# A change to a kernel

A Trainium2 kernel in raw Bass. Each change is traced through the code before it is run; then its result is given, and at the end why.

## The inputs

From the reference program:

~~~python
D_MODEL = 2048
BATCH = 1
SEQ = 512
DEPTH = 1
CHUNK = 64
Q_BLOCK = 128
ROPE_THETA = 10000.0
EPS = 1e-6
MIX_WIDTH = D_MODEL
HEAD_DIM = 128
A_WIDTH = MIX_WIDTH // 2
B_WIDTH = MIX_WIDTH - A_WIDTH
A_HEADS = A_WIDTH // HEAD_DIM
B_HEADS = B_WIDTH // HEAD_DIM
IDX_HEADS = 16
IDX_DIM = 64
TOPK_MAX = 256
SPLITS = (A_WIDTH, A_WIDTH, A_WIDTH, A_WIDTH, IDX_HEADS * IDX_DIM, IDX_DIM, IDX_HEADS,
          B_WIDTH, B_WIDTH, B_WIDTH, B_WIDTH)
N_IN = sum(SPLITS)
DEPTH_2 = 2
SB_HEADS = 8
SB_HEAD_DIM = 128
SB_WIDTH = SB_HEADS * SB_HEAD_DIM
POOL_WINDOWS = (2, 4, 8, 16)
POOL_GROUPS = len(POOL_WINDOWS)
POOL_WIDTH = D_MODEL - SB_WIDTH
POOL_GROUP_DIM = POOL_WIDTH // POOL_GROUPS
MIX_WIDTH_2 = SB_WIDTH + POOL_WIDTH
EVEN_IN = 4 * SB_WIDTH + 2 * POOL_WIDTH
BLOCK_Q = 128
RWKV_HEAD_DIM = 64
RWKV_HEADS = D_MODEL // RWKV_HEAD_DIM
DECAY_LORA = 96
ICLR_LORA = 96
GN_EPS = 64e-5
L2_EPS = 1e-12
LN_EPS = 1e-5
DEEPNORM_ALPHA = (2 * DEPTH_2) ** 0.25
def setup_inputs(seed=0):
    out = dict(first_inputs(seed))
    for name, value in second_inputs(seed + 1).items():
        if name != "x":
            out[name + "_2"] = value
    return out
def setup_inputs(seed=0):
    import zlib
    import numpy as np
    out = dict(_drawn_inputs(seed))
    spreads = {}
    factors = {'ada_b': 4.129,
     'norm_g': 8.0,
     'q_norm_g': 8.0,
     'k_norm_g': 8.0,
     'idx_k_norm_g': 8.0,
     'hgrn_lb_logits': 8.0,
     'hgrn_norm_g': 8.0,
     'ev_pool_scale_2': 4.14,
     'od_w1_2': 8.0,
     'od_w2_2': 8.0,
     'od_a0_2': 8.0,
     'od_k_k_2': 36.091,
     'od_k_a_2': 6.318,
     'od_gn_w_2': 6.85,
     'od_gn_b_2': 25.707}
    for name, (base, spread) in spreads.items():
        noise = np.random.default_rng([zlib.crc32(name.encode()), seed]).standard_normal(out[name].shape)
        drawn = base * np.exp(spread * noise) if base else spread * noise
        out[name] = jnp.asarray(drawn.astype(out[name].dtype))
    for name, factor in factors.items():
        out[name] = (out[name] * factor).astype(out[name].dtype)
    return out
~~~

## The kernel

This version passes the check below. Parts that the changes do not touch are left out, as marked.

~~~python
import math
from contextlib import ExitStack
import numpy as np
import concourse.bass as bass
from concourse import mybir
F32 = mybir.dt.float32
F32R = mybir.dt.float32r
I32 = mybir.dt.int32
ACT = mybir.ActivationFunctionType
ALU = mybir.AluOpType
AX = mybir.AxisListType
P = 128
SEQ = 512
D = 2048
KT = D // P
TB = SEQ // P
LORA = 96
KW_W = 256
SLOTS = 4
SKT = KT // SLOTS
GC = 512
# ... lines 22 to 31 left out
ALPHA = 4.0 ** 0.25
ATT_SCALE = HD ** -0.5
IDX_SCALE = IDX_DIM ** -0.5
# ... lines 35 to 40 left out
G_ATT = G_QI + 2
G_HG = G_ATT + HEADS
G_OUT1 = G_HG + HEADS
G_EVA = G_OUT1 + 4
G_POOL = G_EVA + HEADS
G_OUT2 = G_POOL + 4
G_LORA = G_OUT2 + 4
G_RW = G_LORA + 1
G_OUT3 = G_RW + 16
# ... lines 50 to 72 left out
CAUSAL = sum(ROW_W)
def wait(eng, sem, value):
    if not isinstance(value, int) or value > 0:
        eng.wait_ge(sem, value)
def tile(buf, i):
    return buf[:, bass.ds(i * SEQ, SEQ)]
def build(nc, xT, positions, cols_d, mats_d, causal_i_d, rows_d, band_d, wpool_d, lora_d, lora1_d, kw_d, ada_d, gate_d, w_d, out):
    ctx = ExitStack()
    with ctx:
        def sb(name, shape, dt=F32):
            return ctx.enter_context(nc.sbuf_tensor(name, shape, dt))
        def sem(name):
            return ctx.enter_context(nc.semaphore(name))
# ... lines 86 to 98 left out
        X = sb("X", [P, KT * SEQ])
# ... lines 100 to 102 left out
        TBL = sb("TBL", [P, CAUSAL + 4 * SEQ])
        COL = sb("COL", [P, NCOLS])
        MOD = sb("MOD", [P, 48])
# ... lines 106 to 110 left out
        SC = sb("SC", [P, 8])
        OMU = sb("OMU", [P, 6 * KT])
        GATE = [sb(f"GATE{r}", [P, SEQ]) for r in range(2)]
        PJ = ctx.enter_context(nc.psum_tensor("PJ", [P, 4, SEQ], F32))
        AB = ctx.enter_context(nc.psum_tensor("AB", [P, 4, SEQ], F32))
        def mat(name):
            i = MATS.index(name)
            return MAT[:, i * P:(i + 1) * P]
        def col(name, i=0):
            return COL[:, bass.ds(COLS[name] + i, 1)]
        def wk(i, n=1):
            return WK[:, i * SEQ:(i + n) * SEQ]
# ... lines 123 to 149 left out
        evac_a = sem("evac_a")
        evac_d = sem("evac_d")
        src_ready = sem("src_ready")
# ... lines 153 to 156 left out
        S = {}
        def s(name):
            if name not in S:
                S[name] = sem(name)
            return S[name]
# ... lines 162 to 169 left out
        def ada_pe(pe, cg, b, squares=False):
# ... lines 171 to 181 left out
                    nc.tensor.matmul(AB[:, 0, :], mat("mean2048"), wk(16 + kt % 2), start=kt == 0,
                                     stop=kt == KT - 1).then_inc(x_sq_used, 1)
# ... lines 184 to 186 left out
            nc.tensor.matmul(AB[0:1, 2 + b, :], SC[:, 3:4], ada_sum(b), start=False, stop=True).then_inc(row_sum, 1)
# ... lines 188 to 193 left out
        def ada_act(act, cg, b):
            act.wait_ge(row_sum, cg + 1)
            wait(act, row_used, cg - 1)
            nc.scalar.activation(ada_row(b), AB[0:1, 2 + b, :], ACT.Copy).then_inc(row_out, 1)
        def ada_dve(dve, cg, b):
            wait(dve, row_sum, cg - 1)
            for k in range(SLOTS):
# ... lines 201 to 206 left out
                else:
                    nc.vector.scalar_tensor_tensor(ada_sum(b), w, c, ada_sum(b), ALU.mult,
                                                   ALU.add).then_inc(ada_added, 1)
        def narrow(buf, w):
            return buf[:, 0:SKT * w].rearrange("p (j n) -> p j n", j=SKT)
        def pe_slot(pe, G, k, refill=None, tiles=4, bank=None, width=P, between=None):
# ... lines 213 to 218 left out
            for n, j in order:
# ... lines 220 to 225 left out
                first, last = k == 0 and j == 0, k == SLOTS - 1 and j == SKT - 1
# ... lines 227 to 233 left out
        def pe_group(pe, G, steps=None, refill=None, tiles=4, bank=None, ago=0, width=P, between=None):
            wait(pe, evac_a, G - ago)
# ... lines 236 to 242 left out
        def act_split(act, G, k, w=GC):
# ... lines 244 to 246 left out
            nc.scalar.activation(WH[k % 2][:, :, 0:w], narrow(RAW[k % 2], w), ACT.Copy).then_inc(wh_ready, 1)
        def dve_split(dve, G, k, w=GC):
            g = SLOTS * G + k
            wait(dve, wh_ready, g + 1)
# ... lines 251 to 257 stand in the diff
                at = COLS["mu"] + KT * m + SKT * k
                nc.vector.tensor_tensor(raw[:, :, (2 + m) * LORA:(3 + m) * LORA], raw[:, :, m * LORA:(m + 1) * LORA],
                                        COL[:, at:at + SKT].unsqueeze(2).to_broadcast([P, SKT, LORA]), ALU.mult)
# ... lines 261 to 266 stand in the diff
        def dve_kw_split(dve, G, k):
            dve_split(dve, G, k, KW_W)
# ... lines 269 to 277 stand in the diff
                if k < SLOTS - 1 and steps is not None:
                    steps(k)
            if not by_tile:
                wait(act, slot_done, SLOTS * (G + 1))
            evac()
# ... lines 283 to 295 stand in the diff
                if k < SLOTS - 1 and steps is not None:
                    steps(k)
            if not by_tile:
                wait(dve, slot_done, SLOTS * (G + 1))
            evac()
# ... lines 301 to 307 stand in the diff
        def act_refill(act, e, src, G, tiles=range(KT)):
            for kt in tiles:
                wait(act, src_ready, KT * e + kt + 1)
                if kt % SKT == 0:
                    wait(act, slot_done, SLOTS * (G - 1) + kt // SKT + 1)
                nc.scalar.activation(tile(XH, kt), src(kt), ACT.Copy).then_inc(xh_ready, 1)
        def dve_refill(dve, e, src, tiles=range(KT)):
            for kt in tiles:
                wait(dve, xh_ready, KT * e + kt + 1)
                nc.vector.tensor_tensor(tile(XL, kt), src(kt), tile(XH, kt).bitcast(F32),
                                        ALU.subtract).then_inc(xl_ready, 1)
        def evac_act_plain(n0, n1, scale0=1.0):
            def f():
                if scale0 != 1.0:
                    nc.scalar.activation(wk(0), PJ[:, 0, :], ACT.Copy, scale=scale0)
                    nc.scalar.activation(wk(1), PJ[:, 1, :], ACT.Copy).then_inc(evac_a, 1)
                else:
                    nc.scalar.activation(WK[:, n0 * SEQ:n1 * SEQ].rearrange("p (b n) -> p b n", n=SEQ),
                                         PJ[:, n0:n1, :], ACT.Copy).then_inc(evac_a, 1)
            return f
        def evac_dve_plain(n0, n1):
            def f():
                nc.vector.tensor_copy(WK[:, n0 * SEQ:n1 * SEQ].rearrange("p (b n) -> p b n", n=SEQ),
                                      PJ[:, n0:n1, :]).then_inc(evac_d, 1)
# ... lines 332 to 367 left out
        def att_act(act, h, k):
            if k == 0:
                wait(act, s("at_stat"), h + 1)
                nc.scalar.activation(wk(6, 2).rearrange("p (b n) -> p b n", n=SEQ), AB[:, 0:2, :], ACT.Sqrt,
                                     bias=SC[:, 0:1]).then_inc(s("at_sd"), 1)
# ... lines 373 to 379 left out
            elif k == 3:
                wait(act, s("at_pt_t"), h + 1)
                nc.scalar.activation(wk(13), AB[:, 0, :], ACT.Copy)
                nc.scalar.activation(wk(14)[:, P:SEQ], AB[:, 1, P:SEQ], ACT.Copy).then_inc(s("at_pt_a"), 1)
        def att_act_pre(act, h, G):
            nc.scalar.drain()
            nc.scalar.activation(wk(4, 2), wk(0, 2), ACT.Square).then_inc(s("at_sq"), 1)
# ... lines 387 to 389 left out
        def att_dve(dve, h, k):
# ... lines 391 to 399 left out
            elif k == 1:
# ... lines 401 to 408 left out
                nc.vector.tensor_tensor(wk(4, 2), wk(0, 2), wk(6, 2), ALU.add).then_inc(s("at_roped"), 1)
# ... lines 410 to 441 left out
        def gate_pool(pool, n, last=False):
            by_tile = lambda a: a.rearrange("p (j n) -> p j n", j=SKT)
# ... lines 444 to 481 left out
        def kw_act(act, k):
            if k == 0:
                wait(act, ix("stat"), 1)
                nc.scalar.activation(wk(6), AB[:, 0, :], ACT.Sqrt, bias=SC[:, 0:1]).then_inc(ix("sd"), 1)
        def kw_act_pre(act):
            nc.scalar.drain()
            nc.scalar.activation(wk(4), wk(0), ACT.Square).then_inc(ix("sq"), 1)
        def kw_dve(dve, k):
# ... lines 490 to 497 left out
            elif k == 1:
# ... lines 499 to 502 left out
                nc.vector.tensor_tensor(wk(9), wk(8), wk(6), ALU.add).then_inc(ix("key"), 1)
        def qi_pe(pe, u, k):
            if k == 0:
                wait(pe, evac_a, G_QI + u + 1)
# ... lines 507 to 525 left out
        def qi_act(act, u, k):
            if k == 1:
                for n in range(32):
# ... lines 529 to 531 left out
                    nc.scalar.activation(wk(13 + n % 2)[:, 0:ROW_W[b]], AB[:, n % 4, 0:ROW_W[b]], ACT.Relu,
                                         scale=IDX_SCALE).then_inc(ix("relu"), 1)
        def qi_dve(dve, u, k):
            if k == 0:
# ... lines 536 to 540 left out
                nc.vector.tensor_tensor(wk(0, 4), wk(0, 4), wk(4, 4), ALU.add).then_inc(ix("roped"), 1)
            elif k == 1:
                for n in range(32):
# ... lines 544 to 550 left out
                    else:
                        nc.vector.scalar_tensor_tensor(acc, r, w, acc, ALU.mult, ALU.add).then_inc(ix("acc"), 1)
# ... lines 553 to 592 left out
        def hg_act_pre(act, h, G):
# ... lines 594 to 600 left out
            nc.scalar.activation(wk(7), wk(6), ACT.Ln).then_inc(hg("logf"), 1)
        def hg_act_decays(act, h):
# ... lines 603 to 609 left out
            nc.scalar.activation(SMALL[:, 16:24], wk(8)[:, CH - 1:SEQ:CH], ACT.Exp).then_inc(hg("exps"), 1)
        def hg_dve_pre(dve, h):
            wait(dve, hg("sig"), h + 1)
            nc.vector.tensor_scalar(wk(6), wk(6), OMLB[:, bass.ds(h, 1)], LB[:, bass.ds(h, 1)], ALU.mult,
                                    ALU.add).then_inc(hg("forget"), 1)
            dve.drain()
            nc.vector.tensor_scalar(wk(1), wk(6), -1.0, 1.0, ALU.mult, ALU.add)
        def hg_dve_decays(dve, h):
# ... lines 618 to 630 left out
            nc.vector.tensor_tensor(chunked(wk(10)), b3[:, :, CH - 1:CH].to_broadcast([P, NCH, CH]), b3,
                                    ALU.subtract).then_inc(hg("sums"), 1)
# ... lines 633 to 645 left out
        def hg_pe(pe, h, k):
# ... lines 647 to 677 left out
            elif k == 4:
                wait(pe, hg("sq"), h + 1)
                nc.tensor.matmul(AB[:, 0, :], mat("mean128"), wk(11), start=True, stop=True).then_inc(hg("ms"), 1)
                gate_pe(pe, HEADS + h)
        def hg_act(act, h, k):
            if k == 0:
                hg_act_decays(act, h)
            elif k == 1:
                wait(act, hg("tok"), h + 1)
                nc.scalar.activation(wk(8), AB[:, 1, :], ACT.Copy).then_inc(hg("kl"), 1)
            elif k == 3:
                wait(act, hg("o"), h + 1)
                nc.scalar.activation(wk(10), AB[:, 3, :], ACT.Copy)
                nc.scalar.activation(wk(11), AB[:, 3, :], ACT.Square).then_inc(hg("sq"), 1)
            elif k == 4:
                wait(act, hg("ms"), h + 1)
                nc.scalar.activation(wk(12), AB[:, 0, :], ACT.Sqrt, bias=SC[:, 0:1]).then_inc(hg("sd"), 1)
        def hg_dve(dve, h, k):
# ... lines 696 to 713 left out
            elif k == 2:
# ... lines 715 to 719 left out
                for c in range(NCH - 1):
                    nc.vector.scalar_tensor_tensor(ST(c + 1), ST(c), SMALL[:, 16 + c:17 + c],
                                                   AB[:, c // 4, (c % 4) * P:(c % 4 + 1) * P], ALU.mult, ALU.add)
                    dve.drain()
                nc.vector.drain().then_inc(hg("state"), 1)
            elif k == 4:
                wait(dve, hg("sd"), h + 1)
                nc.vector.reciprocal(wk(12), wk(12))
                dve.drain()
                nc.vector.scalar_tensor_tensor(wk(10), wk(10), col("hg"), wk(12), ALU.mult, ALU.mult)
                dve.drain()
                gate_dve(dve, HEADS + h)
# ... lines 732 to 742 stand in the diff
            def f():
                wait(act, s("res_added"), g)
                for j in (2, 3):
                    scale = MOD[:, bass.ds(32 + n + j, 1)] if gate else 1.0
                    m = nc.scalar.activation(wk(14 + j), bank[:, j, :], ACT.Copy, scale=scale)
                m.then_inc(evac_a, 1)
            return f
        def out_dve(dve, g, n, kind, bank, G):
            def f():
                if kind == 3:
                    wait(dve, x_back, 64)
                else:
                    wait(dve, s("res_in"), 16 * g + 16)
                for j in range(4):
                    if j == 2:
                        wait(dve, evac_a, G + 1)
                    y = bank[:, j, :] if j < 2 else wk(14 + j)
                    x = tile(X, n + j)
                    if kind == 1:
                        if j < 2:
                            m = nc.vector.scalar_tensor_tensor(x, y, MOD[:, bass.ds(32 + n + j, 1)], wk(j), ALU.mult,
                                                               ALU.add)
                        else:
                            m = nc.vector.tensor_tensor(x, y, wk(j), ALU.add)
                    else:
                        m = nc.vector.scalar_tensor_tensor(x, x if kind == 3 else wk(j), ALPHA, y, ALU.mult, ALU.add)
                    if j == 1:
                        m.then_inc(evac_d, 1)
                if kind == 1:
# ... lines 772 to 789 stand in the diff
            if j == 3:
                m.then_inc(s("ln_mean"), 1)
        def ln_ms_pe(pe, l, j):
            pe.wait_ge(s("ln_sq"), KT * l + EARLY + j + 1)
# ... lines 794 to 802 stand in the diff
                ln_off_pe(pe, l, 1)
# ... lines 804 to 811 stand in the diff
            if kt == 0:
# ... lines 813 to 838 stand in the diff
                    nc.scalar.activation(tile(XH, kt), tile(X, kt), ACT.Identity, scale=col("ln_g", kt),
                                         bias=col("ln_b", kt)).then_inc(xh_ready, 1)
                else:
# ... lines 842 to 862 stand in the diff
                else:
                    dve.wait_ge(slot_done, SLOTS * (G + 1))
# ... lines 865 to 906 stand in the diff
        PK = lambda i, kb: WK[:, i * SEQ + COL_O[kb]:i * SEQ + COL_O[kb] + COL_W[kb]]
        BASE = 2 * HEADS
        def sb_act_pre(act, h, G):
# ... lines 910 to 912 left out
        def sb_pe(pe, h, k):
# ... lines 914 to 916 left out
            elif k == 1:
# ... lines 918 to 943 left out
        def sb_act(act, h, k):
            if k == 1:
# ... lines 946 to 953 left out
                nc.scalar.activation(a, a, ACT.Ln, bias=SC[:, 3:4]).then_inc(sk("log"), 1)
            elif k == 2:
                wait(act, sk("arg"), h + 1)
                nc.scalar.activation(WK[:, 7 * SEQ:7 * SEQ + CAUSAL], WK[:, 4 * SEQ:4 * SEQ + CAUSAL],
                                     ACT.Exp).then_inc(sk("w"), 1)
# ... lines 959 to 1001 left out
        def pool_pe(pe, g, k):
            if k == 0:
                wait(pe, evac_a, G_POOL + 1 + g)
# ... lines 1005 to 1027 left out
        def pool_act(act, g, k):
            if k == 0:
                wait(act, pk("u_t"), g + 1)
                nc.scalar.activation(wk(4), AB[:, 0, :], ACT.Copy).then_inc(pk("u_a"), 1)
            elif k == 1:
                wait(act, pk("pooled"), g + 1)
                nc.scalar.activation(blocks4(wk(6, 2)), AB[:, 2:4, :], ACT.Copy).then_inc(pk("copied"), 1)
# ... lines 1035 to 1048 left out
        def mix_act(act, e, k, G):
            for kt in range(SKT * k, SKT * (k + 1)):
                wait(act, xl_ready, KT * e + kt - 7)
                nc.scalar.activation(wk(4 + kt % 8), tile(X, kt), ACT.Identity, bias=ZERO,
                                     scale=OMU[:, bass.ds(KT * (e - 3) + kt, 1)]).then_inc(s("mix_scaled"), 1)
            act_refill(act, e, lambda kt: wk(4 + kt % 8), G, range(SKT * k, SKT * (k + 1)))
        def mix_dve(dve, e, k):
            for kt in range(SKT * k, SKT * (k + 1)):
                mixed = wk(4 + kt % 8)[:, 1:SEQ]
                wait(dve, s("mix_scaled"), KT * (e - 5) + kt + 1)
                nc.vector.scalar_tensor_tensor(mixed, tile(X, kt)[:, 0:SEQ - 1], col("mu", KT * (e - 3) + kt),
                                               mixed, ALU.mult, ALU.add).then_inc(src_ready, 1)
# ... lines 1061 to 1063 left out
        def lora_act(act):
            nc.scalar.activation(blocks4(wk(12, 2))[0:LORA], AB[0:LORA, 2:4, :], ACT.Copy).then_inc(evac_a, 1)
        def lora_dve(dve):
            dve.wait_ge(evac_a, G_LORA + 1)
# ... lines 1068 to 1071 left out
        def rw_act(act, n, bank):
            def f():
                wait(act, s("rk_stored"), 16 * n)
                nc.scalar.activation(blocks4(wk(0, 2)), bank[:, 0:2, :], ACT.Copy).then_inc(evac_a, 1)
# ... lines 1076 to 1189 left out
        def pe_lora(pe, q):
# ... lines 1191 to 1193 left out
            nc.tensor.matmul(bank(3), LW2(q)[:, P:2 * P], TA[0:LORA, :], start=True, stop=True).then_inc(wv("lora"), 1)
        def pe_ss(pe, q):
            pe.wait_ge(wv("kksq"), q + 1)
            nc.tensor.matmul(bank(SUM_BANK(q)), mat("ones64"), ws(T_NORM), start=True, stop=True).then_inc(wv("ss"), 1)
# ... lines 1198 to 1385 left out
        def act_token(act, q, i):
            dst, b = ((T_DT, 5), (T_KT, 1), (T_VT, 5), (T_ET, 1))[i]
            act.wait_ge(wv("tok"), 4 * q + i + 1)
            A(ws(kept(q) + dst), bank(b), ACT.Copy).then_inc(wv("tok_sb"), 1)
        def act_r1(act, q):
            act.wait_ge(wv("r1"), q + 1)
            A(ws(kept(q) + T_R1), bank(1), ACT.Copy, scale=-1.0).then_inc(wv("tok_sb"), 1)
        def act_level(act, v, l):
            act.wait_ge(wv("w"), 2 * v + l + 1)
            A(ws(T_W), bank(4), ACT.Copy).then_inc(wv("w_sb"), 1)
# ... lines 1396 to 1402 left out
        def act_oa(act, t):
            act.wait_ge(wv("oa"), t + 1)
            wait(act, wv("done"), t - 1)
            A(by_parity(ws(T_O(t))), banks(2)[:, :, 0:SEQ // 2].rearrange("p b (m n) -> p b m n", n=CH),
              ACT.Copy).then_inc(wv("oa_sb"), 1)
        def act_out_square(act, t):
            act.wait_ge(wv("o"), t + 1)
            A(ws(T_O2), ws(T_O(t)), ACT.Square).then_inc(wv("osq"), 1)
        def act_out_norm(act, t):
# ... lines 1412 to 1414 left out
            A(ws(T_O2), ws(T_O2), ACT.Exp, scale=-0.5).then_inc(wv("ors"), 1)
# ... lines 1416 to 1451 left out
        def dve_sums(dve, q):
            dve.wait_ge(wv("sig"), q + 1)
            nc.vector.tensor_tensor_scan(ws(T_B), RSET, ws(T_LOGW), 0.0, ALU.mult, ALU.add).then_inc(wv("sums"), 1)
        def dve_sums_before(dve, q):
            dve.drain()
            V(ws(T_BP), ws(T_B), ws(T_LOGW), ALU.subtract).then_inc(wv("sums"), 1)
# ... lines 1458 to 1514 left out
        def dve_hop(dve, t, c):
            dve.wait_ge(wv("hop"), 7 * t + c)
            STT(state(c + 1), bank(6 + c % 2)[:, 0:CH], DEC(t)[:, c:c + 1], ws(T_GG)[:, c * CH:(c + 1) * CH],
                ALU.mult, ALU.add).then_inc(wv("st"), 1)
        def dve_out(dve, t):
            dve.wait_ge(wv("hop"), 7 * t + 7)
            dve.wait_ge(wv("oa_sb"), t + 1)
            V(ws(T_O(t))[:, CH:], ws(T_O(t))[:, CH:], bank(0)[:, CH:], ALU.add).then_inc(wv("o"), 1)
# ... lines 1523 to 1575 left out
        def _(sp):
# ... lines 1577 to 1617 left out
            sp.wait_ge(wl_ready, SLOTS * G_OUT3 - 1)
# ... lines 1619 to 1621 left out
            sp.wait_ge(wl_ready, SLOTS * G_OUT3)
            sp.wait_ge(slot_done, SLOTS * G_OUT3)
# ... lines 1624 to 1634 left out
            def w_load_last(k):
                wait(sp, wl_ready, SLOTS * G_OUT3 + k - 1)
                sp.dma_start(RAW[k % 2][:, :], w_d[G_OUT3 - G_QI - 1, k]).then_inc(raw_in[k % 2], 16)
# ... lines 1638 to 1652 left out
        def _(pool):
# ... lines 1654 to 1659 left out
            gate_pool(pool, KT - 1, last=True)
            pool.dma_start(BAND, band_d).then_inc(side_in[1], 16)
            pool.wait_ge(s("mix_done"), 2 * HEADS)
            for g in range(4):
                wait(pool, s("res_added"), g)
                src = xT.rearrange("(k p) n -> p k n", p=P)
                pool.dma_start(blocks4(wk(0, 4)), src[:, 4 * g:4 * g + 4, :]).then_inc(s("res_in"), 16)
                pool.wait_ge(s("res_added"), g + 1)
# ... lines 1668 to 1671 left out
                pool.dma_start(WP, wpool_d[g]).then_inc(pk("w_in"), 16)
            pool.wait_ge(s("mix_done"), PBASE + 4)
            pool.wait_ge(s("res_stored"), 64)
            for g in range(4):
# ... lines 1676 to 1682 stand in the diff
                               blocks4(X[:, 4 * g * SEQ:4 * (g + 1) * SEQ])).then_inc(s("res_stored"), 16)
            pool.dma_start(RSET, rows_d[:, 0:SEQ]).then_inc(s("reset_in"), 16)
            for n in range(16):
                m, g = n // 4, n % 4
                pool.wait_ge(evac_a, G_RW + n + 1)
# ... lines 1688 to 1690 left out
            pool.wait_ge(wl_ready, SLOTS * G_OUT3)
            pool.wait_ge(slot_done, SLOTS * G_OUT3)
            nc.gpsimd.memset(YT(0), 0.0)
            nc.gpsimd.memset(ws(T_F, 2), 0.0)
            nc.gpsimd.memset(ws(T_N5, 2), 0.0)
# ... lines 1696 to 1702 stand in the diff
            pe.wait_ge(ones_set, 1)
            for cg in range(6):
                if cg == 1:
                    pe.wait_ge(consts_in, 48)
# ... lines 1707 to 1720 left out
            def pe_out(G0, refill, steps=None):
                pe_group(pe, G0, refill=refill, bank=PJ, ago=1, steps=steps)
                pe_group(pe, G0 + 1, bank=AB, ago=1)
                with pe.Fori(1, 2) as i:
                    pe_group(pe, G0 + 2 * i, bank=PJ, ago=1)
                    pe_group(pe, G0 + 2 * i + 1, bank=AB, ago=1)
# ... lines 1727 to 1733 stand in the diff
                for j in ((0, 1), (2, 3, 4), (), (), ())[k]:
                    hg_pe(pe, HEADS - 1, j)
            pe_out(G_OUT1, 1, last_hg_pe)
            pe_group(pe, G_EVA, refill=2)
# ... lines 1738 to 1744 left out
            pe_out_ln(G_OUT2, 3, 0)
            pe_group(pe, G_LORA, refill=4, bank=AB, ago=1, width=LORA)
            with pe.Fori(0, 3) as m:
                for g in range(4):
                    pe_group(pe, G_RW + 4 * m + g, refill=5 + m if g == 0 else None, bank=(PJ, AB)[g % 2], ago=1)
# ... lines 1750 to 1752 left out
            pe.wait_ge(evac_a, G_OUT3)
            pe.wait_ge(evac_d, G_OUT3)
# ... lines 1755 to 1758 left out
        def _(act):
# ... lines 1760 to 1762 left out
            for kt in range(KT):
# ... lines 1764 to 1766 left out
                nc.scalar.activation(wk(16 + kt % 2), tile(X, kt), ACT.Square).then_inc(x_sq, 1)
# ... lines 1768 to 1774 left out
            nc.scalar.activation(wk(16), AB[:, 0, :], ACT.Sqrt, bias=SC[:, 0:1]).then_inc(x_sd, 1)
# ... lines 1776 to 1788 left out
            act_group(act, G_ATT, evac_act_plain(0, 2), steps=lambda k: qi_act(act, 1, k),
                      pre=lambda: att_act_pre(act, 0, G_ATT))
            with act.Fori(1, HEADS) as h:
                act_group(act, G_ATT + h, evac_act_plain(0, 2), steps=lambda k: att_act(act, h - 1, k),
                          pre=lambda: att_act_pre(act, h, G_ATT + h))
            act_group(act, G_HG, evac_act_plain(0, 2), steps=lambda k: att_act(act, HEADS - 1, k),
                      pre=lambda: hg_act_pre(act, 0, G_HG))
            with act.Fori(1, HEADS) as h:
                act_group(act, G_HG + h, evac_act_plain(0, 2), steps=lambda k: hg_act(act, h - 1, k),
                          pre=lambda: hg_act_pre(act, h, G_HG + h))
# ... lines 1799 to 1804 left out
            def act_out(G0, done, gate, next_split=act_split):
# ... lines 1806 to 1808 left out
                for j, bank in enumerate((PJ, AB)):
                    act_group(act, G0 + 2 + j, out_act(act, done + 2 + j, 8 + 4 * j, gate, bank),
                              next_split=next_split if j else act_split)
# ... lines 1812 to 1814 left out
            act_group(act, G_EVA, evac_act_plain(0, 2, ATT_SCALE), pre=lambda: sb_act_pre(act, 0, G_EVA))
            with act.Fori(1, HEADS) as h:
                act_group(act, G_EVA + h, evac_act_plain(0, 2, ATT_SCALE), steps=lambda k: sb_act(act, h - 1, k),
                          pre=lambda: sb_act_pre(act, h, G_EVA + h))
            act_group(act, G_POOL, evac_act_plain(0, 2), steps=lambda k: sb_act(act, HEADS - 1, k),
                      pre=lambda: pool_act_pre(act, 0, G_POOL))
            with act.Fori(1, 4) as g:
                act_group(act, G_POOL + g, evac_act_plain(0, 2), steps=lambda k: pool_act(act, g - 1, k),
                          pre=lambda: pool_act_pre(act, g, G_POOL + g))
            for k in range(5):
# ... lines 1825 to 1836 stand in the diff
                for g in range(4):
                    act_group(act, G_RW + 4 * m + g, rw_act(act, 4 * m + g, (PJ, AB)[g % 2]),
                              steps=(lambda k: k < SLOTS and mix_act(act, 6 + m, k, G_RW + 4 * m + 4)) if g == 3
                              else None)
            for g in range(4):
                act_group(act, G_RW + 12 + g, rw_act(act, 12 + g, (PJ, AB)[g % 2]), last=g == 3,
                          steps=(lambda k: first_act(act, k)) if g == 3 else None)
            def last_refill_act(tiles):
                for kt in tiles:
                    act.wait_ge(wv("done"), kt + 1)
                    nc.scalar.activation(tile(XH, kt), wk(kt), ACT.Copy).then_inc(xh_ready, 1)
# ... lines 1848 to 1853 left out
            act_split(act, G_OUT3, 0)
            act.wait_ge(wv("done"), PAIRS - 2)
            last_refill_act(range(10))
            act.wait_ge(wv("done"), PAIRS - 1)
            last_refill_act(range(10, PAIRS - 1))
            act_out_square(act, PAIRS - 1)
            act_out_norm(act, PAIRS - 1)
# ... lines 1861 to 1868 stand in the diff
        def _(dve):
            nc.vector.memset(SC[:, 0:1], RMS_EPS)
            nc.vector.memset(SC[:, 1:2], LN_EPS)
            nc.vector.memset(SC[:, 2:3], GN_EPS)
            nc.vector.memset(SC[:, 3:4], 1.0).then_inc(ones_set, 1)
            nc.vector.memset(SC[:, 4:5], 0.5 * 20 * math.log(2))
            nc.vector.memset(SC[:, 5:6], 0.0)
            nc.vector.memset(SC[:, 6:7], 1e-30)
            dve.wait_ge(cols_in, 16)
            nc.vector.tensor_scalar(OMU[:, :], COL[:, COLS["mu"]:COLS["mu"] + 6 * KT], -1.0, 1.0, ALU.mult, ALU.add)
# ... lines 1879 to 1930 left out
            for k in range(SLOTS):
                tiles = range(SKT * k, SKT * (k + 1))
                for kt in tiles:
                    nc.vector.tensor_scalar(tile(X, kt), tile(X, kt), MOD[:, 16 + kt:17 + kt], MOD[:, kt:kt + 1],
                                            ALU.mult, ALU.add).then_inc(src_ready, 1)
# ... lines 1936 to 1947 left out
            dve_group(dve, G_HG, evac_dve_plain(2, 4), steps=lambda k: att_dve(dve, HEADS - 1, k),
                      pre=lambda: hg_dve_pre(dve, 0))
            with dve.Fori(1, HEADS) as h:
                dve_group(dve, G_HG + h, evac_dve_plain(2, 4), steps=lambda k: hg_dve(dve, h - 1, k),
                          pre=lambda: hg_dve_pre(dve, h))
            dve.drain().then_inc(src_ready, KT - 1)
# ... lines 1954 to 1959 left out
            def dve_out(G0, done, kind, next_split=dve_split):
# ... lines 1961 to 1964 left out
                for j, bank in enumerate((PJ, AB)):
                    G = G0 + 2 + j
                    dve_group(dve, G, out_dve(dve, done + 2 + j, 8 + 4 * j, kind, bank, G),
                              next_split=next_split if j else dve_split)
            dve.drain().then_inc(src_ready, 1)
            dve_refill(dve, 1, lambda kt: tile(X, kt), range(KT - SKT, KT))
            dve_out(G_OUT1, 0, 1)
            dve.drain().then_inc(src_ready, KT)
            dve_refill(dve, 2, lambda kt: tile(X, kt))
            dve_group(dve, G_EVA, evac_dve_plain(2, 4))
            with dve.Fori(1, HEADS) as h:
                dve_group(dve, G_EVA + h, evac_dve_plain(2, 4), steps=lambda k: sb_dve(dve, h - 1, k))
            dve_group(dve, G_POOL, evac_dve_plain(2, 4), steps=lambda k: sb_dve(dve, HEADS - 1, k))
            with dve.Fori(1, 4) as g:
                dve_group(dve, G_POOL + g, evac_dve_plain(2, 4), steps=lambda k: pool_dve(dve, g - 1, k))
            for k in range(5):
                pool_dve(dve, 3, k)
            dve.drain().then_inc(src_ready, KT)
            dve_refill(dve, 3, lambda kt: tile(X, kt))
# ... lines 1984 to 1995 stand in the diff
                              steps=(lambda k: k < SLOTS and mix_dve(dve, 6 + m, k)) if g == 3 else None)
            nc.vector.tensor_scalar(OMKA, COL[:, COLS["k_a"]:COLS["k_a"] + KT], -1.0, 1.0, ALU.mult, ALU.add)
            dve.drain()
            dve.wait_ge(s("reset_in"), 16)
            for g in range(4):
                dve_group(dve, G_RW + 12 + g, rw_dve(dve, 12 + g, (PJ, AB)[g % 2]), last=g == 3,
# ... lines 2002 to 2004 left out
            dve_split(dve, G_OUT3, 0)
            dve.drain()
            dve_refill(dve, 9, lambda kt: wk(kt), range(4))
            nc.vector.memset(SUM, 0.0)
            wv_dve(dve, PAIRS)
            dve.drain()
            dve_refill(dve, 9, lambda kt: wk(kt), range(4, 8))
# ... lines 2012 to 2020 stand in the diff
    k, m = i[:, None], i[None, :]
    same64 = (k // 64 == m // 64)
    f = {
        "ident": k == m, "mean128": np.full((P, P), 1 / 128), "mean64": same64 / 64, "ones64": same64 * 1.0,
        "mean2048": np.full((P, P), 1 / D),
# ... lines 2026 to 2122 left out
~~~

## The check

Each version is built for the chip and then run in the instruction-level simulator with its race detector on. The run must end, and the outputs must be finite and agree with the reference within bounds. A version can fail by a data race, a semaphore race, a deadlock, NaN or inf, wrong values, a read of memory that it has not written, or a refusal by the build. The simulator fills memory that was never written with NaN and refuses most reads of bytes that still belong to an earlier tile. The race detector takes semaphore waits and drains, with what follows from them, as order. Queue order serves between TensorE's matmuls and transposes, except in the row-tile case below; on another engine it does not order a compute instruction's write after an earlier compute instruction's read, whatever the distance. It also counts as data races, when nothing orders them, two engines on one PSUM bank and 32-partition quadrant, reads included; two matmuls from different row tiles of one tiling mode into one bank and quadrant; and two Pool instructions in which different Q7 cores both read or both write the same 16 partitions, the cores being counted from each operand's start partition. A wait on an engine's compute instruction covers its earlier compute instructions. Most reads of SBUF or PSUM bytes last written under another tensor's name are refused, padding included.

## Change 1, to the kernel above

~~~diff
--- before.py
+++ after.py
@@ -251,7 +251,7 @@
             nc.vector.tensor_tensor(WL[k % 2][:, :, 0:w], narrow(RAW[k % 2], w),
                                     WH[k % 2][:, :, 0:w].bitcast(F32), ALU.subtract).then_inc(wl_ready, 1)
         s("lora_scaled")
-        def dve_lora_split(dve, G, k):
+        def dve_lora_scale(dve, G, k):
             raw = narrow(RAW[k % 2], 4 * LORA)
             wait(dve, raw_in[k % 2], 16 * (2 * G + k // 2 + 1))
             for m in range(2):
@@ -261,6 +261,8 @@
             dve.drain()
             nc.vector.tensor_tensor(raw[:, :, 0:2 * LORA], raw[:, :, 0:2 * LORA], raw[:, :, 2 * LORA:4 * LORA],
                                     ALU.subtract).then_inc(s("lora_scaled"), 1)
+        def dve_lora_split(dve, G, k):
+            dve_lora_scale(dve, G, k)
             dve_split(dve, G, k, 4 * LORA)
         def act_kw_split(act, G, k):
             act_split(act, G, k, KW_W)
@@ -269,9 +271,10 @@
         def act_lora_split(act, G, k):
             act.wait_ge(s("lora_scaled"), k + 1)
             act_split(act, G, k, 4 * LORA)
-        def act_group(act, G, evac, steps=None, pre=None, last=False, split=act_split, next_split=act_split, by_tile=False):
+        def act_group(act, G, evac, steps=None, pre=None, last=False, split=act_split, next_split=act_split, by_tile=False,
+                      ahead=2):
             for k in range(SLOTS):
-                if 0 < k < SLOTS - 1:
+                if ahead - 1 <= k < SLOTS - 1:
                     split(act, G, k + 1)
                 elif k and not last:
                     next_split(act, G + 1, 0)
@@ -283,13 +286,14 @@
             if steps is not None:
                 steps(3)
                 steps(4)
-            if not last:
+            if not last and not by_tile:
                 next_split(act, G + 1, 1)
             if pre is not None:
                 pre()
-        def dve_group(dve, G, evac, steps=None, pre=None, last=False, split=dve_split, next_split=dve_split, by_tile=False):
+        def dve_group(dve, G, evac, steps=None, pre=None, last=False, split=dve_split, next_split=dve_split, by_tile=False,
+                      ahead=2):
             for k in range(SLOTS):
-                if 0 < k < SLOTS - 1:
+                if ahead - 1 <= k < SLOTS - 1:
                     split(dve, G, k + 1)
                 elif k and not last:
                     next_split(dve, G + 1, 0)
@@ -301,7 +305,7 @@
             if steps is not None:
                 steps(3)
                 steps(4)
-            if not last:
+            if not last and not by_tile:
                 next_split(dve, G + 1, 1)
             if pre is not None:
                 pre()
@@ -732,11 +736,10 @@
                 nc.vector.tensor_tensor(tile(X, HEADS + h), wk(10), wk(5), ALU.mult).then_inc(s("mix_done"), 1)
         SUM, SHIFT = TBL[:, 0:SEQ], TBL[:, SEQ:2 * SEQ]
         SQR = [TBL[:, (2 + i) * SEQ:(3 + i) * SEQ] for i in range(2)]
-        SUMQ, OFF = TBL[:, 4 * SEQ:5 * SEQ], TBL[:, 5 * SEQ:6 * SEQ]
+        SUMQ, ESQ = TBL[:, 4 * SEQ:5 * SEQ], TBL[:, 5 * SEQ:6 * SEQ]
         RSTD = SUM
         EARLY = KT - 4
-        OFF_DVE = 4
-        POOL_STEPS = EARLY - 1 + KT - OFF_DVE
+        AHEAD = 5
         for name in ("in", "added", "stored"):
             s("res_" + name)
         def out_act(act, g, n, gate, bank):
@@ -772,18 +775,20 @@
                     dve.drain().then_inc(s("res_added"), 1)
                 else:
                     dve.drain().then_inc(s("res_added"), 1)
-                    for j in range(4):
-                        nc.vector.tensor_tensor(SUM, SUM, tile(X, n + j), ALU.add)
-                        dve.drain()
-                    if n == EARLY - 4:
-                        dve.drain().then_inc(s("ln_sum"), 1)
+                    if n == 0:
+                        for j in range(4):
+                            m = nc.vector.tensor_tensor(SUM, SUM, tile(X, j), ALU.add)
+                            dve.drain()
+                        m.then_inc(s("ln_sum"), 1)
             return f
         for name in ("sum", "mean", "shift", "tile", "xc", "sq", "added", "ms", "sd", "scaled", "out"):
             s("ln_" + name)
-        def ln_mean_pe(pe, l, k):
-            if k == 0:
+        def ln_mean_pe(pe, l, g, k):
+            if g == 1 and k == 0:
                 pe.wait_ge(s("ln_sum"), l + 1)
                 nc.tensor.matmul(PJ[:, 0, :], mat("mean2048"), SUM, start=True, stop=True).then_inc(s("ln_mean"), 1)
+            elif g == 1 and k == 3:
+                pe.wait_ge(s("ln_shift"), 2 * l + 1)
         def ln_off_pe(pe, l, j):
             pe.wait_ge(s("ln_xc"), KT * l + EARLY + j + 1)
             m = nc.tensor.matmul(PJ[:, 1, :], mat("mean2048"), tile(X, EARLY + j), start=j == 0, stop=j == 3)
@@ -794,9 +799,10 @@
             nc.tensor.matmul(PJ[:, 2, :], mat("mean2048"), SQR[j % 2], start=False, stop=j == 3
                              ).then_inc(s("ln_ms"), 1)
         def ln_between_pe(pe, l, n):
-            if n == 1:
-                pe.wait_ge(s("ln_added"), POOL_STEPS * l + EARLY - 1)
+            if n == 0:
+                pe.wait_ge(s("ln_added"), (EARLY - 1) * (l + 1))
                 nc.tensor.matmul(PJ[:, 2, :], mat("mean2048"), SUMQ, start=True, stop=False)
+            elif n == 1:
                 ln_off_pe(pe, l, 0)
             elif n == 2:
                 ln_ms_pe(pe, l, 0)
@@ -804,8 +810,8 @@
                 ln_ms_pe(pe, l, 1)
         def ln_last_pe(pe, l):
             ln_off_pe(pe, l, 2)
+            ln_off_pe(pe, l, 3)
             ln_ms_pe(pe, l, 2)
-            ln_off_pe(pe, l, 3)
             ln_ms_pe(pe, l, 3)
         def ln_square_act(act, l, kt):
             act.wait_ge(s("ln_xc"), KT * l + kt + 1)
@@ -813,26 +819,28 @@
                 nc.scalar.activation(SUMQ, tile(X, 0), ACT.Square).then_inc(s("ln_sq"), 1)
                 return
             if kt < EARLY + 2:
-                wait(act, s("ln_added"), POOL_STEPS * l + kt - 2)
+                wait(act, s("ln_added"), (EARLY - 1) * l + kt - 2)
             else:
                 act.wait_ge(s("ln_ms"), 4 * l + kt - EARLY - 1)
             nc.scalar.activation(SQR[kt % 2], tile(X, kt), ACT.Square).then_inc(s("ln_sq"), 1)
-        def ln_steps_act(act, l, k):
-            if k == 1:
+        def ln_steps_act(act, l, g, k):
+            if g == 1 and k == 1:
                 act.wait_ge(s("ln_mean"), 2 * l + 1)
-                nc.scalar.activation(SHIFT, PJ[:, 0, :], ACT.Copy, scale=D / (P * EARLY)).then_inc(s("ln_shift"), 1)
-            if k in (1, 2):
-                for kt in range(EARLY // 2 * (k - 1), EARLY // 2 * k):
+                nc.scalar.activation(SHIFT, PJ[:, 0, :], ACT.Copy, scale=D / (P * 4)).then_inc(s("ln_shift"), 1)
+            if g and k == 2:
+                for kt in range(4 * g - 4, 4 * g):
                     ln_square_act(act, l, kt)
         def ln_last_act(act, l):
             for kt in range(EARLY, KT):
                 ln_square_act(act, l, kt)
+            nc.scalar.activation(SC[:, 7:8], SC[:, 3:4], ACT.Ln)
             act.wait_ge(s("ln_mean"), 2 * l + 2)
-            nc.scalar.activation(OFF, PJ[:, 1, :], ACT.Copy).then_inc(s("ln_shift"), 1)
-            nc.scalar.activation(SHIFT, PJ[:, 1, :], ACT.Square).then_inc(evac_a, 1)
+            nc.scalar.activation(ESQ, PJ[:, 1, :], ACT.Square).then_inc(evac_a, 1)
         def ln_act(act, l):
             act.wait_ge(s("ln_sd"), 2 * l + 1)
-            nc.scalar.activation(RSTD, RSTD, ACT.Sqrt, bias=SC[:, 1:2]).then_inc(s("ln_sd"), 1)
+            nc.scalar.activation(RSTD, RSTD, ACT.Ln, bias=SC[:, 1:2])
+            act.drain()
+            nc.scalar.activation(RSTD, RSTD, ACT.Exp, scale=-0.5).then_inc(s("ln_sd"), 1)
             for kt in range(KT):
                 if l == 0:
                     act.wait_ge(src_ready, KT * 4 + kt + 1)
@@ -842,21 +850,29 @@
                     act.wait_ge(s("ln_scaled"), kt + 1)
                 nc.scalar.activation(tile(X, kt), tile(X, kt), ACT.Identity, scale=col("ln_g", KT * l + kt),
                                      bias=col("ln_b", KT * l + kt)).then_inc(s("ln_out"), 1)
-        def ln_steps_dve(dve, l, k):
-            if k not in (1, 2):
-                return
-            if k == 1:
+                if l == 0 and kt == 1:
+                    act_lora_split(act, G_LORA, 1)
+                elif l == 0 and kt == 8:
+                    act_lora_split(act, G_LORA, 2)
+        def ln_steps_dve(dve, l, g, k):
+            if g and k == 1:
                 dve.wait_ge(s("ln_shift"), 2 * l + 1)
-            for kt in range(EARLY // 2 * (k - 1), EARLY // 2 * k):
-                nc.vector.tensor_tensor(tile(X, kt), tile(X, kt), SHIFT, ALU.subtract).then_inc(s("ln_xc"), 1)
-            if k == 2:
-                if l == 0:
-                    dve.wait_ge(s("res_in"), 16 * 8)
-                for j in range(4):
-                    x = tile(X, EARLY + j)
-                    nc.vector.scalar_tensor_tensor(x, x if l else wk(j), ALPHA, SHIFT, ALU.mult, ALU.subtract)
-                dve.drain()
+                for kt in range(4 * g - 4, 4 * g):
+                    nc.vector.tensor_tensor(tile(X, kt), tile(X, kt), SHIFT, ALU.subtract).then_inc(s("ln_xc"), 1)
+                if g == 3:
+                    if l == 0:
+                        dve.wait_ge(s("res_in"), 16 * 8)
+                    for j in range(4):
+                        x = tile(X, EARLY + j)
+                        nc.vector.scalar_tensor_tensor(x, x if l else wk(j), ALPHA, SHIFT, ALU.mult, ALU.subtract)
+            elif g and k == 2:
+                for kt in range(max(1, 4 * g - 4), 4 * g):
+                    dve.wait_ge(s("ln_sq"), KT * l + kt + 1)
+                    nc.vector.tensor_tensor(SUMQ, SUMQ, SQR[kt % 2], ALU.add).then_inc(s("ln_added"), 1)
+                    dve.drain()
         def ln_last_dve(dve, l, G):
+            if l == 0:
+                dve_lora_scale(dve, G_LORA, 1)
             for j in range(4):
                 if j < 3:
                     dve.wait_ge(s("ln_tile"), 3 * l + j + 1)
@@ -865,42 +881,33 @@
                 x = tile(X, EARLY + j)
                 nc.vector.tensor_tensor(x, x, AB[:, j, :], ALU.add).then_inc(s("ln_xc"), 1)
             dve.drain().then_inc(evac_d, 1)
+        def ln_off_dve(kt):
+            return nc.vector.tensor_tensor(tile(X, kt), tile(X, kt), PJ[:, 1, :], ALU.subtract)
         def ln_dve(dve, l):
-            dve.wait_ge(s("ln_shift"), 2 * l + 2)
-            nc.vector.tensor_tensor(tile(X, 0), tile(X, 0), OFF, ALU.subtract).then_inc(s("res_added"), 1)
+            dve.wait_ge(evac_a, (G_OUT3 if l else G_OUT2) + 4)
             dve.wait_ge(s("ln_ms"), 4 * l + 4)
-            dve.wait_ge(evac_a, (G_OUT3 if l else G_OUT2) + 4)
-            nc.vector.tensor_tensor(RSTD, PJ[:, 2, :], SHIFT, ALU.subtract).then_inc(s("ln_sd"), 1)
-            for kt in range(1, OFF_DVE):
-                nc.vector.tensor_tensor(tile(X, kt), tile(X, kt), OFF, ALU.subtract)
+            nc.vector.tensor_tensor(RSTD, PJ[:, 2, :], ESQ, ALU.subtract).then_inc(s("ln_sd"), 1)
+            for kt in range(AHEAD):
+                m = ln_off_dve(kt)
+            m.then_inc(s("res_added"), 1)
             dve.wait_ge(s("ln_sd"), 2 * l + 2)
-            nc.vector.reciprocal(RSTD, RSTD)
-            dve.drain()
             for kt in range(KT):
-                if kt >= OFF_DVE:
-                    dve.wait_ge(s("ln_added"), POOL_STEPS * l + EARLY + kt - OFF_DVE)
                 m = nc.vector.tensor_tensor(tile(X, kt), tile(X, kt), RSTD, ALU.mult)
-                if l:
-                    m.then_inc(s("ln_scaled"), 1)
-                    continue
-                m.then_inc(src_ready, 1)
-                if kt > 1:
+                m.then_inc(s("ln_scaled") if l else src_ready, 1)
+                if kt + AHEAD < KT:
+                    ln_off_dve(kt + AHEAD)
+                if l == 0 and kt > 1:
                     ln_split_dve(dve, kt - 2)
+                if l == 0 and kt == 4:
+                    dve_split(dve, G_LORA, 1, 4 * LORA)
+                elif l == 0 and kt == 10:
+                    dve_lora_split(dve, G_LORA, 2)
             if l == 0:
                 for kt in range(KT - 2, KT):
                     ln_split_dve(dve, kt)
         def ln_split_dve(dve, kt):
             dve.wait_ge(s("ln_out"), kt + 1)
             dve_refill(dve, 4, lambda kt: tile(X, kt), range(kt, kt + 1))
-        def ln_pool(pool, l):
-            for kt in range(1, EARLY):
-                pool.wait_ge(s("ln_sq"), KT * l + kt + 1)
-                if kt > 1:
-                    pool.drain()
-                nc.gpsimd.tensor_tensor(SUMQ, SUMQ, SQR[kt % 2], ALU.add).then_inc(s("ln_added"), 1)
-            pool.wait_ge(s("ln_shift"), 2 * l + 2)
-            for kt in range(OFF_DVE, KT):
-                nc.gpsimd.tensor_tensor(tile(X, kt), tile(X, kt), OFF, ALU.subtract).then_inc(s("ln_added"), 1)
         sk = lambda n: s("sb_" + n)
         for name in ("gs", "v_t", "v", "zt", "z", "abs", "log", "sp", "later", "arg", "w", "o"):
             sk(name)
@@ -1676,7 +1683,6 @@
                 wait(pool, s("res_added"), 4 + g)
                 pool.dma_start(blocks4(wk(0, 4)), x1_d[4 * g:4 * g + 4].rearrange("k p n -> p k n")
                                ).then_inc(s("res_in"), 16)
-            ln_pool(pool, 0)
             pool.wait_ge(s("ln_out"), KT)
             for g in range(4):
                 pool.dma_start(x1_d[4 * g:4 * g + 4].rearrange("k p n -> p k n"),
@@ -1696,7 +1702,6 @@
             nc.gpsimd.drain().then_inc(wv("y_zero"), 1)
             for t in range(PAIRS):
                 wv_pool(pool, t)
-            ln_pool(pool, 1)
         @block.tensor
         def _(pe):
             pe.wait_ge(silu_c, 1)
@@ -1727,7 +1732,7 @@
             def pe_out_ln(G0, refill, l):
                 for g in range(4):
                     pe_group(pe, G0 + g, refill=refill if g == 0 else None, bank=(PJ, AB)[g % 2], ago=1,
-                             steps=(lambda k: ln_mean_pe(pe, l, k)) if g == 3 else None,
+                             steps=lambda k: ln_mean_pe(pe, l, g, k),
                              between=(lambda n: ln_between_pe(pe, l, n)) if g == 3 else None)
                 ln_last_pe(pe, l)
             def last_hg_pe(k):
@@ -1825,12 +1830,13 @@
                 pool_act(act, 3, k)
             act_refill(act, 3, lambda kt: tile(X, kt), G_OUT2)
             for g in range(3):
-                act_group(act, G_OUT2 + g, out_act(act, 4 + g, 4 * g, False, (PJ, AB)[g % 2]))
-            act_group(act, G_OUT2 + 3, lambda: ln_last_act(act, 0), steps=lambda k: ln_steps_act(act, 0, k),
+                act_group(act, G_OUT2 + g, out_act(act, 4 + g, 4 * g, False, (PJ, AB)[g % 2]),
+                          steps=lambda k: ln_steps_act(act, 0, g, k))
+            act_group(act, G_OUT2 + 3, lambda: ln_last_act(act, 0), steps=lambda k: ln_steps_act(act, 0, 3, k),
                       next_split=act_lora_split, by_tile=True)
             ln_act(act, 0)
             act_group(act, G_LORA, lambda: lora_act(act), steps=lambda k: k < SLOTS and mix_act(act, 5, k, G_RW),
-                      split=act_lora_split)
+                      split=act_lora_split, ahead=3)
             act.wait_ge(evac_d, G_LORA + 1)
             nc.scalar.activation(TW[0:LORA], TW[0:LORA], ACT.Tanh)
             with act.Fori(0, 3) as m:
@@ -1861,8 +1867,9 @@
             act_split(act, G_OUT3, 1)
             last_refill_act(range(PAIRS - 1, PAIRS))
             for g in range(3):
-                act_group(act, G_OUT3 + g, out_act(act, 8 + g, 4 * g, False, (PJ, AB)[g % 2]))
-            act_group(act, G_OUT3 + 3, lambda: ln_last_act(act, 1), steps=lambda k: ln_steps_act(act, 1, k), last=True,
+                act_group(act, G_OUT3 + g, out_act(act, 8 + g, 4 * g, False, (PJ, AB)[g % 2]),
+                          steps=lambda k: ln_steps_act(act, 1, g, k))
+            act_group(act, G_OUT3 + 3, lambda: ln_last_act(act, 1), steps=lambda k: ln_steps_act(act, 1, 3, k), last=True,
                       by_tile=True)
             ln_act(act, 1)
         @block.vector
@@ -1984,12 +1991,13 @@
             nc.vector.memset(SUM, 0.0)
             dve.drain()
             for g in range(3):
-                dve_group(dve, G_OUT2 + g, out_dve(dve, 4 + g, 4 * g, 2, (PJ, AB)[g % 2], G_OUT2 + g))
+                dve_group(dve, G_OUT2 + g, out_dve(dve, 4 + g, 4 * g, 2, (PJ, AB)[g % 2], G_OUT2 + g),
+                          steps=lambda k: ln_steps_dve(dve, 0, g, k))
             dve_group(dve, G_OUT2 + 3, lambda: ln_last_dve(dve, 0, G_OUT2 + 3),
-                      steps=lambda k: ln_steps_dve(dve, 0, k), next_split=dve_lora_split, by_tile=True)
+                      steps=lambda k: ln_steps_dve(dve, 0, 3, k), next_split=dve_lora_split, by_tile=True)
             ln_dve(dve, 0)
             dve_group(dve, G_LORA, lambda: lora_dve(dve), steps=lambda k: k < SLOTS and mix_dve(dve, 5, k),
-                      split=dve_lora_split)
+                      split=dve_lora_split, ahead=3)
             with dve.Fori(0, 3) as m:
                 for g in range(4):
                     dve_group(dve, G_RW + 4 * m + g, rw_dve(dve, 4 * m + g, (PJ, AB)[g % 2]),
@@ -2012,9 +2020,10 @@
             dve_split(dve, G_OUT3, 1)
             dve_refill(dve, 9, lambda kt: wk(kt), range(8, KT))
             for g in range(3):
-                dve_group(dve, G_OUT3 + g, out_dve(dve, 8 + g, 4 * g, 3, (PJ, AB)[g % 2], G_OUT3 + g))
+                dve_group(dve, G_OUT3 + g, out_dve(dve, 8 + g, 4 * g, 3, (PJ, AB)[g % 2], G_OUT3 + g),
+                          steps=lambda k: ln_steps_dve(dve, 1, g, k))
             dve_group(dve, G_OUT3 + 3, lambda: ln_last_dve(dve, 1, G_OUT3 + 3),
-                      steps=lambda k: ln_steps_dve(dve, 1, k), last=True, by_tile=True)
+                      steps=lambda k: ln_steps_dve(dve, 1, 3, k), last=True, by_tile=True)
             ln_dve(dve, 1)
 def constants():
     i = np.arange(P)
~~~

### Trace

1. The hunks in order.
 - `dve_lora_split` is divided into `dve_lora_scale` and `dve_split` (RAW, `lora_scaled`).
 - `act_group` and `dve_group` gain `ahead=2`, and the test becomes `ahead - 1 <= k < SLOTS - 1`. With `by_tile`, the trailing `next_split(G + 1, 1)` is dropped.
 - `OFF` becomes `ESQ` in TBL; `OFF_DVE` and `POOL_STEPS` go, and `AHEAD = 5` comes in.
 - `out_dve` adds only tiles 0 to 3 into SUM.
 - `ln_mean_pe`, `ln_between_pe`, `ln_last_pe`, `ln_steps_act`, `ln_last_act`, `ln_act`, `ln_steps_dve`, `ln_last_dve` and `ln_dve` are rescheduled (PJ banks 0 to 2, SQR, SUMQ, SHIFT, SC column 7).
 - `ln_pool` and its two calls are removed.
 - The callers pass `g`, and both G_LORA groups pass `ahead=3`.

2. SUM and the early mean. `if n == 0:` adds four tiles, draining each, and `m.then_inc(s("ln_sum"), 1)` marks the last add. PE waits `ln_sum >= l + 1` in group 1, which runs in AB, and writes PJ bank 0. Group 0's DVE evacuation of PJ bank 0 precedes that sum. The scale `D / (P * 4)` is 4, and 4/2048 is 1/512, the mean over 4·128 rows. The value is consistent.

3. Does group 2 overwrite PJ bank 0 too soon? The `k == 3` arm waits `ln_shift >= 2 * l + 1`. PE's calls to `steps` are left out, so where that arm runs is unseen. For l = 0 the value is 1, and ACT supplies it at g = 1, k = 1.

4. SQR and SUMQ with Pool removed. The waits gone with `ln_pool` are on `ln_sq` and on the second `ln_shift`. DVE now waits `ln_sq >= KT * l + kt + 1` for each tile and drains after each add. ACT's square kt waits `ln_added >= kt - 2` at l = 0: kt = 3 waits 1 (tile 1 added, SQR[1] free), kt = 7 waits 5, kt = 13 waits 11. Additions total 11 per l, matching `(EARLY - 1) * (l + 1)`. The counts agree.

5. PJ bank 1 has new DVE reads in `ln_off_dve`. ACT reads the same bank for ESQ, and that read increments `evac_a`. DVE first executes `dve.wait_ge(evac_a, (G_OUT3 if l else G_OUT2) + 4)`, so the two reads cannot coincide. The operand is a single PSUM input, legal for VectorE. SC column 7 lies inside `[P, 8]`, and its source, column 3, was set with `ones_set`.

6. In-place offset and multiply for l = 0. Tile 5's offset is issued after multiply 0; multiply 5 follows later. At kt = 3, `ln_split_dve(1)` waits `ln_out >= 2`, which ACT reaches after `src_ready` from multiply 1, and multiply 1 comes after offset 5. The same distance holds for a middle tile, 10 (split at kt = 8 waits on multiply 6), and for the last, 15. For l = 1 these split waits are absent, so multiply 5 has no printed wait after offset 5; that place comes late and is kept open.

7. Early lora splits. Slot 0 is split at k = 3 of group G_OUT2+3. Slot 1: `dve_lora_scale` runs in `ln_last_dve`, ACT splits after kt = 1, DVE after kt = 4. Slot 2: ACT issues it after kt = 8 and needs `lora_scaled >= 3`. DVE scales it at kt = 10 after `ln_split_dve(8)`, which needs `ln_out >= 9`, and ACT has posted that by kt = 8. No cycle arises here. After `ln_act` and `ln_dve`, `wh_ready` stands at 4·G_LORA + 3 and `lora_scaled` at 3.

8. The G_LORA group with `ahead=3`. Is slot 3 the only split left before G_RW's first? Running the loop:
 - k = 0: `2 <= 0` is false, and `elif k` is false.
 - k = 1: `2 <= 1` is false, so `elif k and not last` is taken, since `last` is False. `next_split(G + 1, 0)` runs.
 - k = 2: `split(G, 3)`.
 - k = 3: `next_split(G + 1, 0)` runs a second time.
 The old condition `0 < k` kept k = 1 out of the `elif`; the new one does not.

9. Following k = 1. Write L for 4·G_LORA. ACT runs `act_split(act, G_RW, 0)`; its waits are left out. At best it completes and `wh_ready` becomes L + 4. DVE runs `dve_split(dve, G_RW, 0)`: g = L + 4, and `wait(dve, wh_ready, g + 1)` needs L + 5.
 ACT at k = 2 runs `act_lora_split(act, G_LORA, 3)`, whose first line is `act.wait_ge(s("lora_scaled"), k + 1)`, so it needs 4. The fourth `lora_scaled` increment comes only from `dve_lora_scale` for slot 3, which DVE issues at k = 2, behind its k = 1 wait. DVE needs ACT's fifth `wh_ready`; ACT needs DVE's fourth `lora_scaled`. If ACT instead blocks earlier, in its own split or steps, DVE still lacks L + 5. This is a certain hang.

10. Could a race be met before it? DVE might take the mistaken `wh_ready` of L + 4 as permission to read WH[1] for slot 3. However, ACT is held before writing WH[1] again and DVE before writing WL[0], so the printed lines show no concurrent writer.

11. `ln_shift` in the second pass. The removed line `activation(OFF, ...).then_inc(s("ln_shift"), 1)` was one of two increments per l. Only the SHIFT activation remains, at g = 1, k = 1, so the total after both passes is 2. With l = 1, DVE executes `dve.wait_ge(s("ln_shift"), 2 * l + 1)`, which needs 3, and PE has the same wait. Nothing printed supplies the third. The old count was 2 after l = 0 and 3 after SHIFT in l = 1. This is a second, independent hang.

12. Weighing. The hang in G_LORA (steps 8 and 9) comes first and holds on every schedule. The `ln_shift` shortfall would stop l = 1 even without it. The l = 1 offset question in step 6 lies behind both. The forecast is a deadlock, ACT waiting on `lora_scaled` and DVE on `wh_ready`.

Verdict before the run: it deadlocks (chance of passing: 2 in 100).

### Result

The version failed with a data race.

~~~text
RaceCondition: Single-core race (core 0)
READ(X) without proper synchronization with prior op WRITE(X) which is DVE instruction #1306, but this READ is only synchronized with DVE instructions through #1305.
Prior Instruction I-17697 : DVE TensorTensor out=[dt.float32@X_set:[[8192, 128], [1, 512]]] in=[dt.float32@X_set:[[8192, 128], [1, 512]], dt.float32@PJ_set+512:[[2048, 128], [1, 512]]] op=AluOpType.subtract 
Current Instruction I-17703 : DVE TensorTensor wait:S[ln_sd]>=2 out=[dt.float32@X_set:[[8192, 128], [1, 512]]] in=[dt.float32@X_set:[[8192, 128], [1, 512]], dt.float32@TBL_set:[[3328, 128], [1, 512]]] op=AluOpType.mult  update:S[src_ready]++1
~~~

## Trying a fix

The update on `src_ready` puts the message in `ln_dve` at `l == 0`. Write #1306 is the offset of tile 0 from PJ bank 1; the read is its multiply. `ln_sd >= 2` comes from ACT's Exp, which had waited only for #1305, the RSTD subtract. The change moved the offsets after it and removed the `reciprocal` and its `dve.drain()`. Offsets 0 to 4 need completion; at `l == 1` so do 5 to 15. A drain whenever `kt % AHEAD == 0` covers each next five, both passes. Two slips lie behind: with `ahead=3`, `elif k` runs `next_split` at k = 1 and 3 (step 8); one `ln_shift` increment per pass remains, against `2 * l + 1` (step 11). These need `k == SLOTS - 1` and `l + 1`.

~~~diff
--- before.py
+++ after.py
@@ -277,5 +277,5 @@
                 if ahead - 1 <= k < SLOTS - 1:
                     split(act, G, k + 1)
-                elif k and not last:
+                elif k == SLOTS - 1 and not last:
                     next_split(act, G + 1, 0)
                 if k < SLOTS - 1 and steps is not None:
@@ -296,5 +296,5 @@
                 if ahead - 1 <= k < SLOTS - 1:
                     split(dve, G, k + 1)
-                elif k and not last:
+                elif k == SLOTS - 1 and not last:
                     next_split(dve, G + 1, 0)
                 if k < SLOTS - 1 and steps is not None:
@@ -789,5 +789,5 @@
                 nc.tensor.matmul(PJ[:, 0, :], mat("mean2048"), SUM, start=True, stop=True).then_inc(s("ln_mean"), 1)
             elif g == 1 and k == 3:
-                pe.wait_ge(s("ln_shift"), 2 * l + 1)
+                pe.wait_ge(s("ln_shift"), l + 1)
         def ln_off_pe(pe, l, j):
             pe.wait_ge(s("ln_xc"), KT * l + EARLY + j + 1)
@@ -857,5 +857,5 @@
         def ln_steps_dve(dve, l, g, k):
             if g and k == 1:
-                dve.wait_ge(s("ln_shift"), 2 * l + 1)
+                dve.wait_ge(s("ln_shift"), l + 1)
                 for kt in range(4 * g - 4, 4 * g):
                     nc.vector.tensor_tensor(tile(X, kt), tile(X, kt), SHIFT, ALU.subtract).then_inc(s("ln_xc"), 1)
@@ -893,4 +893,6 @@
             dve.wait_ge(s("ln_sd"), 2 * l + 2)
             for kt in range(KT):
+                if kt % AHEAD == 0:
+                    dve.drain()
                 m = nc.vector.tensor_tensor(tile(X, kt), tile(X, kt), RSTD, ALU.mult)
                 m.then_inc(s("ln_scaled") if l else src_ready, 1)
~~~

The drains at kt = 0, 5, 10 and 15 finish offsets 0 to 4, 5 to 9, 10 to 14 and 15 before their multiplies. G_LORA then splits slot 3 at k = 2 and the next group's slot 0 once, at k = 3; groups with `ahead=2` keep their order. `ln_shift` reaches 1 and 2 as waited. The second pass now uses TBL in earlier groups, after a WKV stage largely left out, and left-out waits may rest on old counts. That is the main risk; a pass is likelier than not. Chance of passing: 77 in 100.

The patched version gave wrong values.

~~~text
output 0 (1, 512, 2048): relative error 5.468e-02 (under 2e-2 is asked for); farthest at (0, 124, 1488): 1.1760764122009277 for 0.7337610125541687
~~~

### A second try, on top of the first

The first try's cause held: the X race is gone and both passes end, so neither hang shows; a value fault that they hid now does. SUM once held all twelve early tiles. Less their own mean, those added nothing to the remaining mean, so `ln_off_pe` could sum only tiles 12 to 15 into PJ bank 1. The change's `if n == 0:` in `out_dve`, with `D / (P * 4)`, makes SHIFT the mean of tiles 0 to 3. Those still cancel; tiles 4 to 11 do not, and bank 1 lacks their sum over 2048. Both `ln_off_dve` and ESQ use it. A repair must add these eight shifted tiles to bank 1. Restoring the twelve-tile SUM would undo the early shift, so PE adds them beside SUMQ, and `ln_off_pe` continues the accumulation.

~~~diff
--- before.py
+++ after.py
@@ -792,5 +792,5 @@
         def ln_off_pe(pe, l, j):
             pe.wait_ge(s("ln_xc"), KT * l + EARLY + j + 1)
-            m = nc.tensor.matmul(PJ[:, 1, :], mat("mean2048"), tile(X, EARLY + j), start=j == 0, stop=j == 3)
+            m = nc.tensor.matmul(PJ[:, 1, :], mat("mean2048"), tile(X, EARLY + j), start=False, stop=j == 3)
             if j == 3:
                 m.then_inc(s("ln_mean"), 1)
@@ -803,4 +803,6 @@
                 pe.wait_ge(s("ln_added"), (EARLY - 1) * (l + 1))
                 nc.tensor.matmul(PJ[:, 2, :], mat("mean2048"), SUMQ, start=True, stop=False)
+                for kt in range(4, EARLY):
+                    nc.tensor.matmul(PJ[:, 1, :], mat("mean2048"), tile(X, kt), start=kt == 4, stop=False)
             elif n == 1:
                 ln_off_pe(pe, l, 0)
~~~

Bank 1 then holds the whole remaining mean: tiles 0 to 3 cancel, the other twelve are summed. The `ln_added` wait at `n == 0` follows DVE's shifts of tiles 4 to 11 and its group 2 evacuation of bank 1. Later writes to those tiles wait for `evac_a`, behind `ln_mean`. No semaphore count changes. Half the gap between two tile means fits an error of a few hundredths. The remaining risk is a second value fault or left-out `between` calls. Chance of passing: 92 in 100.

The patched version passed the check.

The run confirms the values with all five earlier hunks in place. No run tested the `elif` or `ln_shift` hunks alone, and the patched version was not run on a chip. The patch cures the faults. At l = 0 the drains at kt = 5, 10 and 15 repeat order that the split waits already give. PE gains eight matmuls per pass. "The change moved the offsets after it" needs narrowing: of the offsets that were already on DVE, only tile 0's moved. Offsets 1 to 3 already followed the RSTD subtraction, and offsets 4 to 15 had run on Pool.

## Why change 1 failed

A wait on another engine's increment covers DVE only through the instruction which that engine had waited for, itself or through other engines; the message's "only synchronized" shows how far that reached here. Queue order on DVE supplies nothing more. Before the change, the `dve.drain()` after `reciprocal` stood between DVE's offsets, tiles 0 to 3, and the multiplies; the `ln_added` waits covered Pool's offsets, tiles 4 to 15.

The second rule is arithmetic. The correction mean must include every shifted tile, except a set of tiles whose shifted values add to zero together, as those do from which the subtracted mean was taken. The twelve-tile SUM gave that before.

On a chip, four other subtractions separate tile 0's write and read. The Trainium skill's Vector engine page measured stale same-engine reads between consecutive operations, removed by one intervening operation. That points to the checker alone objecting to this pair, which was not run on a chip; the wrong mean is in the arithmetic itself.

The trace in hindsight. Step 6 went wrong. It began with "Tile 5's offset is issued after multiply 0" and tested tiles 5, 10 and 15, never the five from `for kt in range(AHEAD)`. Listing the waits and drains removed with `reciprocal`, and asking what `ln_sd` covers, would have shown the gap before G_LORA. Its open l = 1 question was the same hazard; the patched version drains there.

Steps 8, 9 and 11 read two real hangs, not met in the first run because the race came first. Step 10 asked whether a race could come before the hang, but looked only at WH and WL, not at X in `ln_dve`. Step 12 put the G_LORA hang rightly before the `ln_shift` one, but both lie behind the race, so its forecast of a deadlock was wrong.

Step 2's "The value is consistent" stopped too early. It checked the scale of the early mean, but not what `ln_off_pe` then had to sum. Following tiles 4 to 11 from SHIFT to PJ bank 1 would have shown the wrong mean that the second run met.

To carry over. When a change removes a drain between writes and reads on VectorE, take the first trip and check which instruction the remaining semaphore round trip started from: it covers nothing that DVE issued after that instruction. When it narrows a sum, follow the tiles left out to every later use that relied on them.
